# A change to a kernel

A Trainium2 kernel in Tile for eight cores. Each change is traced through the code before it is run; then its result is given, and at the end why.

## The inputs

From the reference program:

~~~python
D_MODEL = 2048
BATCH = 1
SEQ = 512
DEPTH = 1
HEAD_DIM = 128
N_HEADS = D_MODEL // HEAD_DIM
N_HEADS_A = N_HEADS // 2
N_HEADS_B = N_HEADS - N_HEADS_A
WIDTH_A = N_HEADS_A * HEAD_DIM
WIDTH_B = N_HEADS_B * HEAD_DIM
DIL_CONFIGS = ((128, 1), (512, 4), (2048, 16))
DIL_BLOCK = 128
NSA_KV_GROUPS = 2
NSA_HPG = N_HEADS_B // NSA_KV_GROUPS
KV_WIDTH_B = NSA_KV_GROUPS * HEAD_DIM
CMP_BLOCK = 32
CMP_STRIDE = 16
CMP_HIDDEN = 2 * HEAD_DIM
SEL_BLOCK = 64
SEL_TOP_N = 16
SEL_FORCED_LOCAL = 2
SEL_Q_CHUNK = 64
FORCE_BONUS = 1.0e3
WIN_SIZE = 512
WIN_BLOCK = 128
N_GATES = 3
FFN_HIDDEN = -(-(8 * D_MODEL) // (3 * 256)) * 256
RMS_EPS = 1e-6
NEG_INF = -1e30
COL_SIZES = (WIDTH_A, WIDTH_A, WIDTH_A,
             WIDTH_B,
             KV_WIDTH_B, KV_WIDTH_B,
             KV_WIDTH_B, KV_WIDTH_B,
             KV_WIDTH_B, KV_WIDTH_B,
             N_HEADS_B * N_GATES)
P_IN = sum(COL_SIZES)
kernel_name = "hybrid_dilated_nsa_swiglu_block"
def setup_float32(seed: int = 0) -> dict:
    key = jax.random.key(0)
    ks = jax.random.split(key, 20)
    f32 = jnp.float32
    nrm = lambda k, shape, fan_in: jax.random.normal(k, shape, f32) * (fan_in ** -0.5)
    gain = lambda k, shape: 1.0 + 0.02 * jax.random.normal(k, shape, f32)
    return {
        "x": jax.random.normal(ks[0], (BATCH, SEQ, D_MODEL), f32),
        "norm1_g": gain(ks[1], (DEPTH, D_MODEL)),
        "w_in": nrm(ks[2], (DEPTH, D_MODEL, P_IN), D_MODEL),
        "cmp_pe_k": 0.1 * jax.random.normal(ks[3], (DEPTH, CMP_BLOCK, HEAD_DIM), f32),
        "cmp_w1_k": nrm(ks[4], (DEPTH, CMP_BLOCK * HEAD_DIM, CMP_HIDDEN), CMP_BLOCK * HEAD_DIM),
        "cmp_w2_k": nrm(ks[5], (DEPTH, CMP_HIDDEN, HEAD_DIM), CMP_HIDDEN),
        "cmp_pe_v": 0.1 * jax.random.normal(ks[6], (DEPTH, CMP_BLOCK, HEAD_DIM), f32),
        "cmp_w1_v": nrm(ks[7], (DEPTH, CMP_BLOCK * HEAD_DIM, CMP_HIDDEN), CMP_BLOCK * HEAD_DIM),
        "cmp_w2_v": nrm(ks[8], (DEPTH, CMP_HIDDEN, HEAD_DIM), CMP_HIDDEN),
        "grp_norm_a": gain(ks[9], (DEPTH, WIDTH_A)),
        "grp_norm_b": gain(ks[10], (DEPTH, WIDTH_B)),
        "w_out": nrm(ks[11], (DEPTH, WIDTH_A + WIDTH_B, D_MODEL), WIDTH_A + WIDTH_B),
        "norm2_g": gain(ks[12], (DEPTH, D_MODEL)),
        "w_gate": nrm(ks[13], (DEPTH, D_MODEL, FFN_HIDDEN), D_MODEL),
        "w_up": nrm(ks[14], (DEPTH, D_MODEL, FFN_HIDDEN), D_MODEL),
        "w_down": nrm(ks[15], (DEPTH, FFN_HIDDEN, D_MODEL), FFN_HIDDEN),
        "final_g": gain(ks[16], (D_MODEL,)),
    }
def setup_float32(seed=0):
    import zlib
    import numpy as np
    out = dict(_drawn_inputs(seed))
    spreads = {}
    factors = {'norm1_g': 2.71,
     'cmp_pe_k': 8.0,
     'grp_norm_a': 15.389,
     'grp_norm_b': 15.802,
     'norm2_g': 5.2,
     'final_g': 8.433,
     'cmp_pe_v': 3.109}
    for name, (base, spread) in spreads.items():
        noise = np.random.default_rng([zlib.crc32(name.encode()), seed]).standard_normal(out[name].shape)
        drawn = base * np.exp(spread * noise) if base else spread * noise
        out[name] = __import__('jax').numpy.asarray(drawn.astype(out[name].dtype))
    for name, factor in factors.items():
        out[name] = (out[name] * factor).astype(out[name].dtype)
    return out
def setup_inputs():
    return {k: jnp.asarray(v).astype(jnp.bfloat16) for k, v in setup_float32(0).items()}
~~~

## The kernel

This version passes the check below.

~~~python
import numpy as np
import concourse.bass as bass
from concourse import mybir
from concourse.libnrt import (
    PhysicalAddress,
    get_dma_mask_from_physical,
    logical_to_physical_core_id,
)
BF = mybir.dt.bfloat16
F32 = mybir.dt.float32
ACTF = mybir.ActivationFunctionType
ALU = mybir.AluOpType
AX = mybir.AxisListType
S, D, HD = 512, 2048, 128
FF = 5632
FC = FF // 8
NODE = 128
NEG = -1e30
EPS = 1e-6
SCALE = 1.0 / float(np.sqrt(128.0))
C8 = ("core_a", "core_b", "hbm")
def input_shard_spec():
    return {
        "w_gate": (None, None, C8),
        "w_up": (None, None, C8),
        "w_down": (None, C8, None),
        "w_out": (None, None, C8),
        "norm2_g": (None, C8),
        "grp_norm_a": (None, C8),
        "grp_norm_b": (None, C8),
    }
def _tables():
    i = np.arange(1, 17, dtype=np.float64)
    slopes = np.exp2(-8.0 * i / 16).astype(np.float32).astype(np.float64)
    sa, sb = slopes[0::2], slopes[1::2]
    p = np.arange(128)[:, None]
    j = np.arange(512)[None, :]
    d = p + 384 - j
    mult = ((d >= 0) & (d <= 128)).astype(int) + ((d >= 0) & (d % 4 == 0)) + ((d >= 0) & (d % 16 == 0))
    lnm = np.where(mult > 0, np.log(np.maximum(mult, 1)), 0.0)
    t = np.arange(512).reshape(4, 128).T[:, :, None]
    c = np.arange(31)[None, None, :]
    rel = t - (16 * c + 31)
    out = np.zeros((8, 128, 1024 + 124), np.float32)
    for r in range(8):
        out[r, :, 0:512] = np.where(mult > 0, -sa[r] * d + lnm, NEG)
        out[r, :, 512:1024] = np.where(d >= 0, -sb[r] * d, NEG)
        out[r, :, 1024:] = np.where(rel >= 0, -sb[r] * rel, NEG).reshape(128, 124)
    return out
def _plan(node_parity, dests, count):
    phys_of = [logical_to_physical_core_id(lg, node_parity, trn_type="TRN2") for lg in range(NODE)]
    progs = {}
    for lg, ps in enumerate(phys_of):
        taken, writes = 0, []
        for rank in dests(lg % 8):
            pd = phys_of[lg - lg % 8 + rank]
            free = get_dma_mask_from_physical(ps, pd) & ~taken
            mine = [e for e in range(16) if free >> e & 1][:count]
            assert len(mine) == count
            eng = sum(1 << e for e in mine)
            taken |= eng
            writes.append((pd, eng))
        progs[ps] = (lg % 8, writes)
    return progs
def _group(rank):
    return [rank - rank % 4 + i for i in range(4)]
def _send(tc, cc, sem, dests, count, pieces_of_rank):
    plans = {}
    for arm in tc.SwitchCoreId([mybir.EngineType.Pool], n=4 * NODE):
        par = arm.node_id_4 & 1
        if par not in plans:
            plans[par] = _plan(par, dests, count)
        rank, writes = plans[par][arm.pa.phys]
        trs = []
        for pd, eng in writes:
            pa = PhysicalAddress.from_phys(pd)
            pieces = [
                ([src], [bass.Dst(dst, rid=pa.rid, pnc=pa.pnc, write_sem=sem.sem)])
                for src, dst in pieces_of_rank(rank)
            ]
            trs.append(bass.RemoteDMATransfer(dma_engine_mask=eng, pieces=pieces))
        cc.remote_dma_fused(trs)
def _group_send(tc, cc, sem, pieces_of_rank):
    _send(tc, cc, sem, _group, 4, pieces_of_rank)
def _pair_send(tc, cc, sem, flip, pieces_of_rank):
    _send(tc, cc, sem, lambda rank: [rank ^ flip], 8, pieces_of_rank)
def kernel(tc, ins, outs):
    nc = tc.nc
    out = outs[0]
    pid = nc.partition_id()
    r4 = pid % 4
    G8 = [list(range(8))]
    v, s, g, te = nc.vector, nc.scalar, nc.gpsimd, nc.tensor
    tabs_d = nc.inline_tensor(_tables(), "biastabs")
    ident_d = nc.inline_tensor(np.eye(128, dtype=np.float32), "ident32")
    bo = (np.kron(np.eye(16), np.ones((8, 8))) / D).astype(np.float32)
    sel8_d = nc.inline_tensor(np.tile(np.eye(8, dtype=np.float32), (1, 16)), "sel8")
    blk_d = nc.inline_tensor(bo, "blockones")
    with (
        tc.sbuf_pool(name="cst", bufs=1) as cst,
        tc.sbuf_pool(name="ovl", bufs=1) as ovl,
        tc.sbuf_pool(name="wk", bufs=3) as wk,
        tc.sbuf_pool(name="wp", bufs=8) as wp,
        tc.sbuf_pool(name="wn", bufs=5) as wn,
        tc.psum_pool(name="pmm", bufs=2) as pmm,
        tc.psum_pool(name="psc", bufs=2) as psc,
        tc.psum_pool(name="ptp", bufs=2) as ptp,
        tc.psum_pool(name="pac", bufs=2) as pac,
    ):
        T = lambda name, shape, dt=BF: cst.tile(shape, dt, name=name)
        O = lambda name, shape, off, dt=BF: ovl.tile(shape, dt, name=name, offset=off)
        xt = [O(f"xt{i}", [128, 1024], 40960 + 2048 * i) for i in range(4)]
        ident = T("ident", [128, 128], F32)
        identb = T("identb", [128, 128])
        ones32 = T("ones32", [128, 128], F32)
        vec1, vecs = T("vec1", [8, 128]), T("vecs", [128, 128])
        wkv, wqb, wka, wqa, wva = [O(nm, [128, 8, 256], 4096 * i) for i, nm in enumerate(("wkv", "wqb", "wka", "wqa", "wva"))]
        wvs = O("wvs", [128, 8, 134], 20480)
        tabs = T("tabs", [128, 1148], F32)
        w1k, w1v = O("w1k", [128, 8, 256], 57344), O("w1v", [128, 8, 256], 61440)
        w2k, w2v = T("w2k", [128, 2, 128]), T("w2v", [128, 2, 128])
        wo = T("wo", [128, 16, 256])
        wga = [O("wga0", [128, 4, 768], 40960)] + [T(f"wga{i}", [128, 4, 768]) for i in range(1, 4)]
        wgb = [O("wgb0", [128, 4, 640], 47104)] + [T(f"wgb{i}", [128, 4, 640]) for i in (1, 2)] + [O("wgb3", [128, 4, 640], 71680)]
        wdn = O("wdn", [128, 6, D], 0)
        xown = T("xown", [128, 4, 256])
        gf = O("gf", [128, 256], 64768)
        gf8 = O("gf8", [8, 256], 63488)
        sel8 = O("sel8", [8, 128], 64000, F32)
        sel8b = O("sel8b", [8, 128], 64512)
        blk = T("blk", [128, 128], F32)
        x2 = ins["x"][0]
        w_in = ins["w_in"][0].rearrange("(k p) c -> p k c", p=128)
        sy = nc.sync
        flow = []
        def ld(dst, src, depth=4):
            inst = sy.dma_start(out=dst, in_=src)
            if len(flow) >= depth:
                tc.add_manual_dep(
                    inst.ins,
                    flow[-depth].ins.name,
                    mybir.DependencyInfo(mybir.DependencyClass.Sync, mybir.DependencyReason.DATA),
                    reason="bounded prefetch queue",
                )
            flow.append(inst)
        hi3 = (r4 + 1) // 4
        m1, m4 = pid % 2, pid // 4
        bsel = (m1 + m4) % 2
        r2 = r4 // 2
        pr = pid // 2
        def wcol(dst, off, n, step=8):
            for k in range(0, 8, step):
                ld(dst[:, k : k + step, :], w_in[:, bass.ds(bsel * 8 + k, step), bass.ds(off, n)])
        def ldx(i):
            ld(xt[i][:], x2[128 * i : 128 * i + 128, bass.ds(bsel * 1024, 1024)])
        ldx(0)
        s.dma_start(out=ident[:], in_=ident_d[:, :])
        g.memset(vecs[:], 0.0)
        ld(vec1[:], ins["norm1_g"][0].rearrange("(k p) -> k p", p=128)[bass.ds(bsel * 8, 8), :])
        for i in range(1, 4):
            ldx(i)
        s.dma_start(out=vecs[0:2, :], in_=ins["norm2_g"][0].rearrange("(k p) -> k p", p=128))
        s.dma_start(out=vecs[2:3, :], in_=ins["grp_norm_a"][0:1, :])
        s.dma_start(out=vecs[3:4, :], in_=ins["grp_norm_b"][0:1, :])
        s.dma_start(out=vecs[32:64, :], in_=ins["cmp_pe_k"][0])
        s.dma_start(out=vecs[64:96, :], in_=ins["cmp_pe_v"][0])
        wcol(wkv, r4 * 256 + hi3 * 256 + 4096, 256, 4)
        wcol(wqb, pr * 256 + 3072, 256, 4)
        wcol(wvs[:, :, 0:128], r2 * 512 + m4 * 128 + 4864, 128)
        wcol(wvs[:, :, 128:134], pr * 6 + 5632, 6)
        wcol(wka, pr * 256 + 1024, 256, 4)
        ld(tabs[:, 512:1148], tabs_d[bass.ds(pid, 1), :, 512:1148].squeeze(0))
        wcol(wqa, pr * 256, 256, 4)
        wcol(wva, pr * 256 + 2048, 256, 4)
        for w1, nm in ((w1k, "cmp_w1_k"), (w1v, "cmp_w1_v")):
            w1d = ins[nm][0].rearrange("(l p) c -> p l c", p=128)
            for l in (0, 4):
                ld(w1[:, l : l + 4, :], w1d[:, bass.ds(r4 * 8 + l, 4), :], 3)
        ld(tabs[:, 0:512], tabs_d[bass.ds(pid, 1), :, 0:512].squeeze(0), 3)
        for w2, nm in ((w2k, "cmp_w2_k"), (w2v, "cmp_w2_v")):
            ld(w2[:], ins[nm][0].rearrange("(j p) c -> p j c", p=128), 3)
        wov = ins["w_out"][0].rearrange("(k p) c -> p k c", p=128)
        for k in (8, 12, 0, 4):
            ld(wo[:, k : k + 4, :], wov[:, k : k + 4, :], 3)
        ld(xown[:], x2.rearrange("(i p) c -> p i c", p=128)[:, :, bass.ds(pid * 256, 256)], 3)
        ld(blk[:], blk_d[:, :])
        gfv = ins["final_g"].rearrange("(f n) -> f n", f=8)
        ld(gf8[:], gfv)
        ld(sel8[:], sel8_d[:, :])
        def late_loads():
            wgv = ins["w_gate"][0].rearrange("(k p) c -> p k c", p=128)
            wuv = ins["w_up"][0].rearrange("(k p) c -> p k c", p=128)
            for k in range(0, 16, 2):
                w, m = wga[k // 4], k % 4
                ld(w[:, m : m + 2, 0:384], wgv[:, k : k + 2, 0:384], 3)
                ld(w[:, m : m + 2, 384:768], wuv[:, k : k + 2, 0:384], 3)
            for q in range(4):
                ks = slice(4 * q, 4 * q + 4)
                ld(wgb[q][:, :, 0:320], wgv[:, ks, 384:704], 2)
                ld(wgb[q][:, :, 320:384], wuv[:, ks, 640:704], 2)
                ld(wgb[q][:, :, 384:640], wuv[:, ks, 384:640], 2)
            wdv = ins["w_down"][0]
            for j in range(5):
                for c in range(0, D, 1024):
                    ld(wdn[:, j, c : c + 1024], wdv[128 * j : 128 * j + 128, c : c + 1024], 2)
            ld(wdn[0:64, 5, :], wdv[640:704, :], 2)
        v.tensor_copy(identb[:], ident[:])
        v.memset(ones32[:], 1.0)
        mhalf = T("mhalf", [128, 8], F32)
        v.memset(mhalf[:], -0.5)
        onesb = T("onesb", [128, 4])
        v.memset(onesb[:], 0.0)
        v.memset(onesb[:, 0:1], 1.0)
        v.memset(onesb[:, 3:4], 1.0)
        sel16 = T("sel16", [16, 2])
        v.tensor_copy(sel16[:, :], ident[0:16, 0:16].rearrange("p (r a) -> p a r", a=2)[:, :, 0])
        for r in range(1, 8):
            v.tensor_tensor(sel16[:], sel16[:], ident[0:16, 2 * r : 2 * r + 2], op=ALU.add)
        vps = ptp.tile([128, 1024], BF, tag="tp")
        te.transpose(vps[:, 0:8], vec1[:], identb[0:8, 0:8])
        g1c = T("g1c", [128, 8], F32)
        v.tensor_copy(g1c[:], vps[:, 0:8])
        vc = T("vc", [128, 128], F32)
        kT = [T(f"kT{t}", [128, 528]) for t in range(4)]
        vS, vW = T("vS", [128, 4, 128]), T("vW", [128, 4, 128])
        hpr = T("hpr", [128, 4, 124], F32)
        oall = [[T(f"oall{h}{a}", [128, 8, 256]) for a in range(2)] for h in range(2)]
        ssall = [T(f"ssall{h}", [16, 256]) for h in range(2)]
        hall = [T(f"hall{h}", [128, 16, 256]) for h in range(2)]
        s2all = [T(f"s2all{h}", [128, 8, 2], F32) for h in range(2)]
        hxr = [T(f"hxr{h}", [128, 2, 256]) for h in range(2)]
        prec = [oall[h][a] for h in range(2) for a in range(2)]
        fall = [hall[i // 2][:, 8 * (i % 2) : 8 * (i % 2) + 8, :] for i in range(4)]
        R = lambda name, shape, off, dt=BF: O(name, shape, 32768 + off, dt)
        rkv, rqb, rka, rqa = [R(nm, [128, 512], o) for nm, o in (("rkv", 0), ("rqb", 1024), ("rka", 3072), ("rqa", 4096))]
        rvs, rva = R("rvs", [128, 268], 2048), R("rva", [128, 4, 128], 5120)
        rssq = R("rssq", [128, 4], 2688, F32)
        pkv, pqb = O("pkv", [128, 2, 512], 49152), O("pqb", [128, 2, 512], 53760)
        pka, pqa = O("pka", [128, 2, 512], 71680), O("pqa", [128, 2, 512], 73728)
        pva = R("pva", [128, 2, 4, 128], 6144)
        pvs = O("pvs", [128, 2, 4, 67], 55808)
        pairs = [rkv, rqb, rka, rqa, rvs, rva, rssq]
        shared = pairs + kT + [vS, vW, hpr] + oall[0] + oall[1] + ssall + hall + s2all + hxr
        with tc.collective(replica_groups=G8, shared_outs=[b[:] for b in shared], sems=32) as cc:
            sems = list(cc.sems)
            def take():
                return sems.pop(0)
            def bcast(dst, src, **kw):
                sem = take()
                n = cc.remote_dma_broadcast_einops(dst, src, remote_sem=sem, **kw)
                cc.wait_inc(sem, n, acquire=[dst])
            def rsqrt_cols(dst, src, mul, n):
                tmp = wk.tile([128, 8], F32, tag="rsq")
                if mul is None:
                    v.tensor_scalar(tmp[:, 0:n], src, EPS, None, op0=ALU.add)
                else:
                    v.tensor_scalar(tmp[:, 0:n], src, mul, EPS, op0=ALU.mult, op1=ALU.add)
                g.tensor_tensor(dst, tmp[:, 0:n], mhalf[:, 0:n], op=ALU.pow)
            def bcast_cols(dst, cols, n):
                ps = ptp.tile([128, 512], F32, tag="tp")
                for i in range(n):
                    dg = wk.tile([128, 128], F32, tag="dg32")
                    v.tensor_scalar(dg[:], ident[:], cols[:, i : i + 1], None, op0=ALU.mult)
                    te.matmul(ps[:, 128 * i : 128 * i + 128], ones32[:], dg[:], start=True, stop=True)
                v.tensor_copy(dst, ps[:, 0 : 128 * n])
            xT = O("xT", [128, 8, S], 24576)
            ssq = T("ssq", [128, 4], F32)
            rstd = T("rstd", [128, 4], F32)
            rbc = T("rbc", [128, S], F32)
            junk = O("junk", [128, 1024], 65536)
            junk2 = T("junk2", [128, 256])
            kvT = O("kvT", [128, S], 52224)
            kaT, qaT, qbT = T("kaT", [128, S]), T("qaT", [128, S]), T("qbT", [128, S])
            vA = T("vA", [128, 4, 128])
            vsw = O("vsw", [128, 4, 64], 53248)
            gates = T("gates", [128, 4, 3], F32)
            def in_norm(h):
                for i in (2 * h, 2 * h + 1):
                    s.activation(junk[:], xt[i][:], ACTF.Square, accum_out=ssq[:, i : i + 1])
                    ps = ptp.tile([128, 8, 128], BF, tag="tp")
                    for k in range(8):
                        te.transpose(ps[:, k, :], xt[i][:, 128 * k : 128 * k + 128], identb[:])
                    v.tensor_tensor(
                        xT[:, :, 128 * i : 128 * i + 128], ps[:], g1c[:].unsqueeze(2).to_broadcast([128, 8, 128]), op=ALU.mult
                    )
            def pair(flip, pieces, acq):
                sem = take()
                _pair_send(tc, cc, sem, flip, pieces)
                cc.wait_inc(sem, 8, acquire=acq, expected_ns=2500)
            def send_ssq():
                pair(1, lambda rank: [(ssq[:], rssq[:])], [rssq[:]])
            def in_rsq():
                st = wk.tile([128, 4], F32, tag="ro")
                v.tensor_tensor(st[:], ssq[:], rssq[:], op=ALU.add)
                rsqrt_cols(rstd[:], st[:], 1.0 / D, 4)
            def in_bc():
                bcast_cols(rbc[:], rstd[:], 4)
            def part_mm(w, h):
                ps = pmm.tile([128, 512], F32, tag="mm")
                for m in range(2):
                    for k in range(8):
                        te.matmul(
                            ps[:, 256 * m : 256 * m + 256], w[:, k, 128 * m : 128 * m + 128], xT[:, k, 256 * h : 256 * h + 256],
                            start=k == 0, stop=k == 7,
                        )
                return ps[:].rearrange("p (m t) -> p m t", m=2)
            def part_copy(ps, part, h):
                s.copy(part[:, :, 256 * h : 256 * h + 256], ps)
            def part_scale(ps, part, h, scl=1.0):
                hs = slice(256 * h, 256 * h + 256)
                v.scalar_tensor_tensor(
                    part[:, :, hs], ps, scl, rbc[:, hs].unsqueeze(1).to_broadcast([128, 2, 256]), op0=ALU.mult, op1=ALU.mult
                )
            def own(part, m, lo, n):
                return part[:].rearrange("p m t -> p (m t)")[:, bass.ds(m * 512 + lo, n)]
            def send_kvp():
                pair(4, lambda rank: [(pkv[:, 1 - rank // 4, :], rkv[:])], [rkv[:]])
            def kv_sum():
                v.tensor_tensor(kvT[:], own(pkv, m4, 0, 512), rkv[:], op=ALU.add)
                v.tensor_tensor(kvT[:], kvT[:], rbc[:], op=ALU.mult)
            def send_qb():
                pair(1, lambda rank: [(pqb[:, 1 - rank % 2, :], rqb[:])], [rqb[:]])
            def qb_sum():
                v.tensor_tensor(qbT[:], own(pqb, m1, 0, 512), rqb[:], op=ALU.add)
            def send_a(h):
                hs, hi = slice(256 * h, 256 * h + 256), slice(2 * h, 2 * h + 2)
                def pieces(rank):
                    m = 1 - rank % 2
                    return [
                        (pka[:, m, hs], rka[:, hs]),
                        (pqa[:, m, hs], rqa[:, hs]),
                        (pva[:, m, hi, :].rearrange("p i d -> p (i d)"), rva[:, hi, :].rearrange("p i d -> p (i d)")),
                    ]
                pair(1, pieces, [rka[:, hs], rqa[:, hs], rva[:, hi, :]])
            def a_sum(h):
                hs, hi = slice(256 * h, 256 * h + 256), slice(2 * h, 2 * h + 2)
                v.tensor_tensor(kaT[:, hs], own(pka, m1, 256 * h, 256), rka[:, hs], op=ALU.add)
                v.tensor_tensor(qaT[:, hs], own(pqa, m1, 256 * h, 256), rqa[:, hs], op=ALU.add)
            def va_sum(h):
                hi = slice(2 * h, 2 * h + 2)
                pv = pva[:].rearrange("p m i d -> p (m i d)")[:, bass.ds(m1 * 512 + 256 * h, 256)]
                v.tensor_tensor(
                    vA[:, hi, :].rearrange("p i d -> p (i d)"), pv, rva[:, hi, :].rearrange("p i d -> p (i d)"), op=ALU.add
                )
            def tok(h):
                ps = pmm.tile([128, 512], F32, tag="mm")
                for ii in range(2):
                    i = 2 * h + ii
                    for k in range(8):
                        te.matmul(ps[:, 134 * ii : 134 * ii + 134], xT[:, k, 128 * i : 128 * i + 128], wvs[:, k, :], start=k == 0, stop=k == 7)
                for ii in range(2):
                    i = 2 * h + ii
                    o = 134 * ii
                    s.copy(pvs[:, :, i, 0:64], ps[:, o : o + 128].rearrange("p (m c) -> p m c", m=2))
                    s.copy(pvs[:, :, i, 64:67], ps[:, o + 128 : o + 134].rearrange("p (m c) -> p m c", m=2))
            def send_vsp():
                pair(1, lambda rank: [(pvs[:, 1 - rank % 2, :, :].rearrange("p i c -> p (i c)"), rvs[:])], [rvs[:]])
            def vs_sum():
                st = wk.tile([128, 4, 67], F32, tag="vst")
                flat = st[:].rearrange("p i c -> p (i c)")
                v.tensor_tensor(flat, pvs[:].rearrange("p m i c -> p (m i c)")[:, bass.ds(m1 * 268, 268)], rvs[:], op=ALU.add)
                v.tensor_tensor(st[:], st[:], rstd[:].unsqueeze(2).to_broadcast([128, 4, 67]), op=ALU.mult)
                v.tensor_copy(vsw[:], st[:, :, 0:64])
                gt = wk.tile([128, 4, 3], F32, tag="gt")
                s.activation(gt[:], st[:, :, 64:67], ACTF.Tanh, scale=0.5)
                v.tensor_scalar(gates[:], gt[:], 0.5, 0.5, op0=ALU.mult, op1=ALU.add)
            def va(h):
                ps = pmm.tile([128, 512], F32, tag="mm")
                for ii in range(2):
                    i = 2 * h + ii
                    for k in range(8):
                        te.matmul(
                            ps[:, 256 * ii : 256 * ii + 256], xT[:, k, 128 * i : 128 * i + 128], wva[:, k, :], start=k == 0, stop=k == 7
                        )
                for ii in range(2):
                    i = 2 * h + ii
                    s.activation(
                        pva[:, :, i, :], ps[:, 256 * ii : 256 * ii + 256].rearrange("p (m d) -> p m d", m=2),
                        ACTF.Copy, scale=rstd[:, i : i + 1],
                    )
            def vec_cols():
                vps2 = ptp.tile([128, 1024], BF, tag="tp")
                te.transpose(vps2[:, 0:128], vecs[:], identb[:])
                v.tensor_copy(vc[:], vps2[:, 0:128])
            def send_kv():
                sem = take()
                _group_send(tc, cc, sem, lambda rank: [(kvT[:], kT[rank % 4][:, 0:S])])
                cc.wait_inc(sem, 16, acquire=[t[:, 0:S] for t in kT], expected_ns=2500)
            def send_vs():
                sem = take()
                def pieces(rank):
                    r = rank % 4
                    dst, c = (vS, vW)[r // 2], 64 * (r % 2)
                    return [(vsw[:, i, :], dst[:, i, c : c + 64]) for i in range(4)]
                _group_send(tc, cc, sem, pieces)
                cc.wait_inc(sem, 16, acquire=[vS[:], vW[:]], expected_ns=2500)
            kcmp = T("kcmp", [128, 31])
            vcmp = T("vcmp", [31, 128])
            hh = T("hh", [128, 2, 2, 31])
            kp = T("kp", [128, 2, 8, 31])
            def compress_pe():
                for t in range(2):
                    src = kT[t][:, bass.ds(r4 * 8, 496)].rearrange("p (c l) -> p l c", l=16)[:, 0:8, :]
                    pe = vc[:, bass.ds(r4 * 8 + 32 + 32 * t, 8)].unsqueeze(2).to_broadcast([128, 8, 31])
                    v.tensor_tensor(kp[:, t, :, :], src, pe, op=ALU.add)
            def compress1():
                ps = pac.tile([128, 512], F32, tag="acc")
                for t, w1 in enumerate((w1k, w1v)):
                    for j in range(2):
                        o = (2 * t + j) * 31
                        for l in range(8):
                            te.matmul(ps[:, o : o + 31], w1[:, l, 128 * j : 128 * j + 128], kp[:, t, l, :], start=l == 0, stop=l == 7)
                return ps
            def compress_send(ps):
                hs = O("hs", [128, 124], 70656, F32)
                v.tensor_copy(hs[:], ps[:, 0:124])
                sem = take()
                _group_send(tc, cc, sem, lambda rank: [(hs[:], hpr[:, rank % 4, :])])
                cc.wait_inc(sem, 16, acquire=[hpr[:]], expected_ns=2500)
            def compress2():
                hx = O("hx", [128, 124], 70144, F32)
                v.tensor_reduce(hx[:], hpr[:].rearrange("p r f -> p f r"), axis=AX.X, op=ALU.add)
                th = O("th", [128, 124], 71168, F32)
                s.activation(th[:], hx[:], ACTF.Tanh, scale=0.5)
                return hx, th
            def compress3(hx, th):
                v.tensor_scalar(th[:], th[:], 0.5, 0.5, op0=ALU.mult, op1=ALU.add)
                v.tensor_tensor(hh[:].rearrange("p t j c -> p (t j c)"), hx[:], th[:], op=ALU.mult)
                ps = pac.tile([128, 512], F32, tag="acc")
                for j in range(2):
                    te.matmul(ps[:, 0:31], w2k[:, j, :], hh[:, 0, j, :], start=j == 0, stop=j == 1)
                for j in range(2):
                    te.matmul(ps[0:31, 128:256], hh[:, 1, j, :], w2v[:, j, :], start=j == 0, stop=j == 1)
                s.copy(kcmp[:], ps[:, 0:31])
                s.copy(vcmp[:], ps[0:31, 128:256])
            def score_of(kind, i):
                qs = slice(128 * i, 128 * i + 128)
                if kind == "C":
                    return 31, qbT[:, qs], kcmp[:], tabs[:, 1024 + 31 * i : 1055 + 31 * i], gates[:, i, 0:1]
                n = 128 * (i + 1)
                qT, kk, t0, gate = {
                    "A": (qaT, kaT, 0, None),
                    "S": (qbT, kT[2], 512, gates[:, i, 1:2]),
                    "W": (qbT, kT[3], 512, gates[:, i, 2:3]),
                }[kind]
                t0 += 384 - 128 * i
                return n, qT[:, qs], kk[:, 0:n], tabs[:, t0 : t0 + n], gate
            def Sc(items):
                sps = psc.tile([128, 512], F32, tag="sc")
                rs = wk.tile([128, 4], F32, tag="rs")
                o, todo, sts = 0, [], []
                for kind, i in items:
                    n, q, k, tab, gate = score_of(kind, i)
                    te.matmul(sps[:, o : o + n], q, k, start=True, stop=True)
                    todo.append((kind, i, n, sps[:, o : o + n], tab, gate))
                    o += n
                for x, (kind, i, n, sp, tab, gate) in enumerate(todo):
                    sb = wk.tile([128, n], F32, tag="sb", name="sb") if n > 31 else wn.tile([128, n], F32, tag="sbs", name="sbs")
                    nm = wn.tile([128, 1], F32, tag="nm")
                    v.tensor_tensor_reduce(sb[:], sp, tab, -1.0, 1e20 if kind == "C" else 3e38, ALU.add, ALU.min, nm[:])
                    pb = wn.tile([128, n], BF, tag="pb" if n > 31 else "pbs")
                    s.activation(pb[:], sb[:], ACTF.Exp, bias=nm[:], scale=-1.0, accum_out=rs[:, x : x + 1])
                    sts.append([kind, i, n, pb, gate])
                return [rs, sts]
            def Dg(grp):
                rs, sts = grp
                m = len(sts)
                if sts[0][0] == "C":
                    v.tensor_scalar(rs[:, 0:m], rs[:, 0:m], 1e-30, None, op0=ALU.max)
                ri = wk.tile([128, 4], F32, tag="ri")
                v.reciprocal(ri[:, 0:m], rs[:, 0:m])
                for x, st in enumerate(sts):
                    dg = wp.tile([128, 128], BF, tag="dgb")
                    if st[4] is None:
                        v.tensor_scalar(dg[:], identb[:], ri[:, x : x + 1], None, op0=ALU.mult)
                    else:
                        v.tensor_scalar(dg[:], identb[:], ri[:, x : x + 1], st[4], op0=ALU.mult, op1=ALU.mult)
                    st.append(dg)
            def P(grp):
                pt = ptp.tile([128, 512], F32, tag="tp")
                ptb = wp.tile([128, 512], BF, tag="ptb")
                o = 0
                rows = 128
                for st in grp[1]:
                    kind, i, n, pb, gate, dg = st
                    if kind == "C":
                        rows, n = 31, 128
                        te.matmul(pt[0:31, o : o + 128], pb[:], dg[:], start=True, stop=True)
                    else:
                        for kb in range(i + 1):
                            te.matmul(
                                pt[:, o + 128 * kb : o + 128 * kb + 128], pb[:, 128 * kb : 128 * kb + 128], dg[:], start=True, stop=True
                            )
                    st.append(ptb[0:rows, o : o + n])
                    o += n
                return ptb[0:rows, 0:o], pt[0:rows, 0:o]
            def Pa(grp):
                d, x = P(grp)
                s.copy(d, x)
            def Pv(grp):
                d, x = P(grp)
                v.tensor_copy(d, x)
            def V(sts, defer=False):
                ops = pac.tile([128, 512], F32, tag="acc")
                o = ops[:, 0:128]
                mm = []
                for kind, i, n, pb, gate, dg, ptb in sts:
                    if kind == "C":
                        mm.append((vcmp[:], ptb))
                    else:
                        vt = {"A": vA, "S": vS, "W": vW}[kind]
                        for kb in range(i + 1):
                            mm.append((vt[:, kb, :], ptb[:, 128 * kb : 128 * kb + 128]))
                for j, (l, r) in enumerate(mm):
                    te.matmul(o, l, r, start=j == 0, stop=j == len(mm) - 1)
                kind, i = sts[0][0:2]
                h, a = i // 2, 0 if kind == "A" else 1
                cs = slice(128 * (i % 2), 128 * (i % 2) + 128)
                def evac():
                    s.activation(osq[h][a][:, cs], o, ACTF.Square)
                    v.tensor_scalar(osend[h][a][:, cs], o, vc[:, 2 + a : 3 + a], None, op0=ALU.mult)
                if defer:
                    return evac
                evac()
            hres = [O(f"hres{h}", [128, 2, 256], 65536, F32) for h in range(2)]
            osend = [[O(f"osend{h}{a}", [128, 256], 52224 + 1024 * h + 512 * a) for a in range(2)] for h in range(2)]
            sssend = [T(f"sssend{h}", [2, 256]) for h in range(2)]
            hsend = [O(f"hsend{h}", [128, 2, 256], 54272 + 1024 * h) for h in range(2)]
            s2send = [T(f"s2send{h}", [128, 2], F32) for h in range(2)]
            osq = [[O(f"osq{h}{a}", [128, 256], 56320 + 512 * a) for a in range(2)] for h in range(2)]
            def send_o(h, a):
                bcast(oall[h][a][:], osend[h][a][:], repeat="R p f -> S p R f")
            def send_ss(h):
                ps = pac.tile([128, 512], F32, tag="acc")
                for a in range(2):
                    te.matmul(ps[0:2, 0:256], onesb[:, 2 * a : 2 * a + 2], osq[h][a][:], start=a == 0, stop=a == 1)
                s.copy(sssend[h][:], ps[0:2, 0:256])
                bcast(ssall[h][:], sssend[h][:], repeat="R a f -> S (R a) f")
            def out_rsq(h):
                pss = psc.tile([128, 512], F32, tag="sc")
                for ii in range(2):
                    cs = slice(128 * ii, 128 * ii + 128)
                    te.matmul(pss[:, 2 * ii : 2 * ii + 2], ssall[h][:, cs], sel16[:], start=True, stop=True)
                ro = wk.tile([128, 4], F32, tag="ro")
                rsqrt_cols(ro[:], pss[:, 0:4], 1.0 / 1024, 4)
                return ro
            def out_mm(h, a):
                ps = pmm.tile([128, 512], F32, tag="mm")
                for ii in range(2):
                    cs = slice(128 * ii, 128 * ii + 128)
                    po = ps[:, 256 * ii : 256 * ii + 256]
                    for r in range(8):
                        te.matmul(po, oall[h][a][:, r, cs], wo[:, 8 * a + r, :], start=r == 0, stop=r == 7)
                return ps
            def out_b(h, a, ps, ro):
                for ii in range(2):
                    i = 2 * h + ii
                    v.scalar_tensor_tensor(
                        hres[h][:, ii, :], ps[:, 256 * ii : 256 * ii + 256], ro[:, 2 * ii + a : 2 * ii + a + 1], xown[:, i, :],
                        op0=ALU.mult, op1=ALU.add,
                    )
            def out_a(h, a, ps, ro):
                hb = O(f"hb{h}", [128, 2, 256], 67584 + 1024 * h)
                for ii in range(2):
                    v.scalar_tensor_tensor(
                        hb[:, ii, :], ps[:, 256 * ii : 256 * ii + 256], ro[:, 2 * ii + a : 2 * ii + a + 1], hres[h][:, ii, :],
                        op0=ALU.mult, op1=ALU.add,
                    )
                return hb
            def out_send(h, hb):
                pt = ptp.tile([128, 2, 2, 128], BF, tag="tp")
                for ii in range(2):
                    for j in range(2):
                        te.transpose(pt[:, j, ii, :], hb[:, ii, 128 * j : 128 * j + 128], identb[:])
                for j in range(2):
                    v.tensor_scalar(hsend[h][:, j, :], pt[:, j, :, :].rearrange("p a b -> p (a b)"), vc[:, j : j + 1], None, op0=ALU.mult)
                bcast(hall[h][:].rearrange("p (r a) f -> p r a f", a=2), hsend[h][:], repeat="R p a f -> S p R a f")
                for ii in range(2):
                    s.activation(junk2[:], hb[:, ii, :], ACTF.Square, accum_out=s2send[h][:, ii : ii + 1])
                bcast(s2all[h][:], s2send[h][:], repeat="R p a -> S p R a")
                bcast(hxr[h][:], hb[:], rearrange="R (S p) i n -> S (p R) i n", sizes={"S": 8, "p": 16})
            actT = O("actT", [128, 6, S], 57344)
            rbt = [None, None]
            def ffn_norm(h):
                s2 = wk.tile([128, 2], F32, tag="s2")
                v.tensor_reduce(s2[:], s2all[h][:].rearrange("p r a -> p a r"), axis=AX.X, op=ALU.add)
                r2 = wk.tile([128, 2], F32, tag="r2")
                rsqrt_cols(r2[:], s2[:], 1.0 / D, 2)
                return r2
            def ffn_bc(h, r2):
                rbt[h] = O(f"rb{h}", [128, 256], 69632 + 1024 * h, F32)
                bcast_cols(rbt[h][:], r2, 2)
            def ffn_half(h):
                hs = slice(256 * h, 256 * h + 256)
                def proj(w4, c0):
                    ps = pmm.tile([128, 512], F32, tag="mm")
                    for k in range(16):
                        te.matmul(ps[:, 0:256], w4[k // 4][:, k % 4, c0 : c0 + 128], hall[h][:, k, :], start=k == 0, stop=k == 15)
                    return ps
                def gate_of(pg, n):
                    gg = wk.tile([128, 256], F32, tag="sb", name="gg")
                    v.tensor_tensor(gg[0:n, :], pg[0:n, 0:256], rbt[h][0:n, :], op=ALU.mult)
                    sg = wk.tile([128, 256], F32, tag="pb", name="sg")
                    s.activation(sg[0:n, :], gg[0:n, :], ACTF.Tanh, scale=0.5)
                    v.scalar_tensor_tensor(gg[0:n, :], sg[0:n, :], 1.0, gg[0:n, :], op0=ALU.add, op1=ALU.mult)
                    return gg
                def act_of(gg, pu, j, n):
                    uu = wp.tile([128, 256], F32, tag="ptb", name="uu")
                    v.scalar_tensor_tensor(uu[0:n, :], pu, 0.5, rbt[h][0:n, :], op0=ALU.mult, op1=ALU.mult)
                    v.tensor_tensor(actT[0:n, j, hs], gg[0:n, :], uu[0:n, :], op=ALU.mult)
                def tile_j(j, r2=None):
                    if j == 5:
                        pg = proj(wgb, 256)
                        gg = gate_of(pg, 64)
                        act_of(gg, pg[64:128, 0:256], 5, 64)
                        return
                    w4, g0, u0 = (wga, 128 * j, 384 + 128 * j) if j < 3 else (wgb, 128 * j - 384, 128 * j)
                    pg = proj(w4, g0)
                    if r2 is not None:
                        ffn_bc(h, r2)
                    gg = gate_of(pg, 128)
                    pu = proj(w4, u0)
                    act_of(gg, pu[:, 0:256], j, 128)
                return tile_j
            def down_cols(i, cs):
                if 0 in cs:
                    pbs[i] = O(f"pbuf{i}", [128, D], 24576 + 4096 * i)
                pb = pbs[i]
                for c in cs:
                    ps = pmm.tile([128, 512], F32, tag="mm")
                    for k in range(6):
                        kk = 128 if k < 5 else 64
                        te.matmul(
                            ps[:], actT[0:kk, k, 128 * i : 128 * i + 128], wdn[0:kk, k, 512 * c : 512 * c + 512],
                            start=k == 0, stop=k == 5,
                        )
                    if c % 2:
                        s.copy(pb[:, 512 * c : 512 * c + 512], ps[:])
                    else:
                        v.tensor_copy(pb[:, 512 * c : 512 * c + 512], ps[:])
            def down_send(i):
                pb = pbs[i]
                bcast(prec[i][:], pb[:], rearrange="R (S p) (f n) -> S (p f) R n", sizes={"S": 8, "p": 16, "f": 8})
            def fin_sum(i):
                ps = psc.tile([128, 512], F32, tag="sc")
                te.matmul(ps[:, 0:256], identb[:], hxr[i // 2][:, i % 2, :], start=True, stop=False)
                for r in range(8):
                    te.matmul(ps[:, 0:256], identb[:], prec[i][:, r, :], start=False, stop=r == 7)
                sq = wk.tile([128, 1], F32, tag="sq")
                s.activation(junk2[:], ps[:, 0:256], ACTF.Square, accum_out=sq[:])
                return ps, sq
            def fin_rms(ps, sq):
                p1 = pac.tile([128, 512], F32, tag="acc")
                te.matmul(p1[:, 0:1], blk[:], sq[:], start=True, stop=True)
                rf = wk.tile([128, 1], F32, tag="rf")
                rsqrt_cols(rf[:], p1[:, 0:1], None, 1)
                return ps, rf
            def fin_out(i, ps, rf):
                fs = O(f"fs{i}", [128, 256], 52224 + 512 * i)
                v.scalar_tensor_tensor(fs[:], ps[:, 0:256], rf[:], gf[:], op0=ALU.mult, op1=ALU.mult)
                bcast(fall[i], fs[:], repeat="R p n -> S p R n")
                ov = out[0, 128 * i : 128 * i + 128, :].rearrange("(r t) (f n) -> t f r n", t=16, f=8)
                sy.dma_start(out=ov, in_=fall[i])
            pbs = {}
            def final_gain():
                gps = ptp.tile([128, 512], F32, tag="tp")
                te.matmul(gps[:, 0:256], sel8b[:], gf8[:], start=True, stop=True)
                v.tensor_copy(gf[:], gps[:, 0:256])
            ET = mybir.EngineType
            with tc.manual_schedule(engines={ET.PE, ET.DVE, ET.Activation, ET.Pool}):
                in_norm(0)
                in_norm(1)
                send_ssq()
                kv0 = part_mm(wkv, 0)
                part_copy(kv0, pkv, 0)
                kv1 = part_mm(wkv, 1)
                part_copy(kv1, pkv, 1)
                in_rsq()
                send_kvp()
                qb0 = part_mm(wqb, 0)
                in_bc()
                part_scale(qb0, pqb, 0, SCALE)
                qb1 = part_mm(wqb, 1)
                part_scale(qb1, pqb, 1, SCALE)
                send_qb()
                kv_sum()
                send_kv()
                tok(0)
                tok(1)
                send_vsp()
                vec_cols()
                ka0 = part_mm(wka, 0)
                part_scale(ka0, pka, 0)
                qb_sum()
                qa0 = part_mm(wqa, 0)
                part_scale(qa0, pqa, 0, SCALE)
                va(0)
                send_a(0)
                b0 = Sc([("S", 0), ("W", 0)])
                b1 = Sc([("S", 1), ("W", 1)])
                compress_pe()
                cps = compress1()
                compress_send(cps)
                vs_sum()
                send_vs()
                Dg(b0)
                Dg(b1)
                ka1 = part_mm(wka, 1)
                part_scale(ka1, pka, 1)
                Pa(b0)
                Pa(b1)
                s2 = Sc([("S", 2)])
                w2_ = Sc([("W", 2)])
                a_sum(0)
                qa1 = part_mm(wqa, 1)
                part_scale(qa1, pqa, 1, SCALE)
                a01 = Sc([("A", 0), ("A", 1)])
                va_sum(0)
                hx, th = compress2()
                va(1)
                send_a(1)
                Dg(a01)
                compress3(hx, th)
                cc_ = Sc([("C", i) for i in range(4)])
                Pv(a01)
                a0, a1 = [[x] for x in a01[1]]
                V(a0)
                V(a1)
                send_o(0, 0)
                Dg(cc_)
                Dg(s2)
                Dg(w2_)
                Pa(cc_)
                cm = cc_[1]
                V(b0[1] + [cm[0]])
                V(b1[1] + [cm[1]])
                send_o(0, 1)
                send_ss(0)
                Pa(s2)
                Pv(w2_)
                a_sum(1)
                va_sum(1)
                late_loads()
                s3 = Sc([("S", 3)])
                w3 = Sc([("W", 3)])
                Dg(s3)
                Dg(w3)
                psa = out_mm(0, 0)
                Pa(s3)
                Pa(w3)
                ro = out_rsq(0)
                psb = out_mm(0, 1)
                out_b(0, 0, psa, ro)
                hb = out_a(0, 1, psb, ro)
                v2 = V(s2[1] + w2_[1] + [cm[2]], True)
                v3 = V(s3[1] + w3[1] + [cm[3]], True)
                out_send(0, hb)
                v2()
                v3()
                send_o(1, 1)
                a2 = Sc([("A", 2)])
                a3 = Sc([("A", 3)])
                Dg(a2)
                Dg(a3)
                Pa(a2)
                Pv(a3)
                V(a2[1])
                V(a3[1])
                send_o(1, 0)
                send_ss(1)
                v.tensor_copy(sel8b[:], sel8[:])
                final_gain()
                r2a = ffn_norm(0)
                gu = ffn_half(0)
                gu(0, r2a)
                gu(1)
                ro = out_rsq(1)
                psb = out_mm(1, 1)
                psa = out_mm(1, 0)
                out_b(1, 1, psb, ro)
                hb = out_a(1, 0, psa, ro)
                gu(2)
                out_send(1, hb)
                gu(3)
                gu(4)
                r2b = ffn_norm(1)
                gu(5)
                gu = ffn_half(1)
                gu(0, r2b)
                for j in range(1, 6):
                    gu(j)
                down_cols(0, (0, 1, 2, 3))
                down_send(0)
                st = None
                for i in range(1, 4):
                    down_cols(i, (0,))
                    if st:
                        fin_out(i - 2, *st)
                    down_cols(i, (1, 2))
                    st = fin_sum(i - 1)
                    down_cols(i, (3,))
                    down_send(i)
                    st = fin_rms(*st)
                fin_out(2, *st)
                fin_out(3, *fin_rms(*fin_sum(3)))
~~~

## The check

Each version is built for the chip and then run in the instruction-level simulator with its race detector on. The run must end, and the outputs must be finite and agree with the reference within bounds. A version can fail by a data race, a semaphore race, a deadlock, NaN or inf, wrong values, a read of memory that it has not written, or a refusal by the build. The simulator fills memory that was never written with NaN and refuses most reads of bytes that still belong to an earlier tile. Tile gives a tile its slot at its first write; tiles of one tag take their slots in the order in which the code first writes them, while other ready work may be reordered; a deadlock over slots is found when the kernel is built. The race detector takes semaphore waits and drains, with what follows from them, as order. Queue order serves between TensorE's matmuls and transposes, except in the row-tile case below; on another engine it does not order a compute instruction's write after an earlier compute instruction's read, whatever the distance. It also counts as data races, when nothing orders them, two engines on one PSUM bank and 32-partition quadrant, reads included; two matmuls from different row tiles of one tiling mode into one bank and quadrant; and two Pool instructions in which different Q7 cores both read or both write the same 16 partitions, the cores being counted from each operand's start partition. A wait on an engine's compute instruction covers its earlier compute instructions. Most reads of SBUF or PSUM bytes last written under another tensor's name are refused, padding included.

## Change 1, to the kernel above

~~~diff
--- before.py
+++ after.py
@@ -259,7 +259,7 @@
             def bcast_cols(dst, cols, n):
                 ps = ptp.tile([128, 512], F32, tag="tp")
                 for i in range(n):
-                    dg = wk.tile([128, 128], F32, tag="dg32")
+                    dg = wn.tile([128, 128], F32, tag="dg32")
                     v.tensor_scalar(dg[:], ident[:], cols[:, i : i + 1], None, op0=ALU.mult)
                     te.matmul(ps[:, 128 * i : 128 * i + 128], ones32[:], dg[:], start=True, stop=True)
                 v.tensor_copy(dst, ps[:, 0 : 128 * n])
@@ -316,8 +316,9 @@
             def send_kvp():
                 pair(4, lambda rank: [(pkv[:, 1 - rank // 4, :], rkv[:])], [rkv[:]])
             def kv_sum():
-                v.tensor_tensor(kvT[:], own(pkv, m4, 0, 512), rkv[:], op=ALU.add)
-                v.tensor_tensor(kvT[:], kvT[:], rbc[:], op=ALU.mult)
+                ps = psc.tile([128, 512], F32, tag="sc")
+                v.tensor_tensor(ps[:], own(pkv, m4, 0, 512), rkv[:], op=ALU.add)
+                v.tensor_tensor(kvT[:], ps[:], rbc[:], op=ALU.mult)
             def send_qb():
                 pair(1, lambda rank: [(pqb[:, 1 - rank % 2, :], rqb[:])], [rqb[:]])
             def qb_sum():
@@ -668,6 +669,8 @@
                 v.tensor_copy(gf[:], gps[:, 0:256])
             ET = mybir.EngineType
             with tc.manual_schedule(engines={ET.PE, ET.DVE, ET.Activation, ET.Pool}):
+                warm = wk.tile([128, 4], F32, tag="ro")
+                s.activation(warm[:], mhalf[:, 0:4], ACTF.Square)
                 in_norm(0)
                 in_norm(1)
                 send_ssq()
@@ -677,69 +680,69 @@
                 part_copy(kv1, pkv, 1)
                 in_rsq()
                 send_kvp()
+                in_bc()
                 qb0 = part_mm(wqb, 0)
-                in_bc()
                 part_scale(qb0, pqb, 0, SCALE)
+                kv_sum()
                 qb1 = part_mm(wqb, 1)
                 part_scale(qb1, pqb, 1, SCALE)
+                send_kv()
                 send_qb()
-                kv_sum()
-                send_kv()
+                vec_cols()
+                ka0 = part_mm(wka, 0)
+                part_scale(ka0, pka, 0)
+                qa0 = part_mm(wqa, 0)
+                part_scale(qa0, pqa, 0, SCALE)
+                qb_sum()
+                compress_pe()
+                b0 = Sc([("S", 0), ("W", 0)])
+                b1 = Sc([("S", 1), ("W", 1)])
+                cps = compress1()
+                compress_send(cps)
+                va(0)
+                send_a(0)
                 tok(0)
                 tok(1)
                 send_vsp()
-                vec_cols()
-                ka0 = part_mm(wka, 0)
-                part_scale(ka0, pka, 0)
-                qb_sum()
-                qa0 = part_mm(wqa, 0)
-                part_scale(qa0, pqa, 0, SCALE)
-                va(0)
-                send_a(0)
-                b0 = Sc([("S", 0), ("W", 0)])
-                b1 = Sc([("S", 1), ("W", 1)])
-                compress_pe()
-                cps = compress1()
-                compress_send(cps)
+                ka1 = part_mm(wka, 1)
+                part_scale(ka1, pka, 1)
+                hx, th = compress2()
+                a_sum(0)
+                va_sum(0)
+                a01 = Sc([("A", 0), ("A", 1)])
+                compress3(hx, th)
+                cc_ = Sc([("C", i) for i in range(4)])
+                Dg(a01)
+                qa1 = part_mm(wqa, 1)
+                part_scale(qa1, pqa, 1, SCALE)
+                Pv(a01)
+                a0, a1 = [[x] for x in a01[1]]
                 vs_sum()
                 send_vs()
-                Dg(b0)
-                Dg(b1)
-                ka1 = part_mm(wka, 1)
-                part_scale(ka1, pka, 1)
-                Pa(b0)
-                Pa(b1)
-                s2 = Sc([("S", 2)])
-                w2_ = Sc([("W", 2)])
-                a_sum(0)
-                qa1 = part_mm(wqa, 1)
-                part_scale(qa1, pqa, 1, SCALE)
-                a01 = Sc([("A", 0), ("A", 1)])
-                va_sum(0)
-                hx, th = compress2()
-                va(1)
-                send_a(1)
-                Dg(a01)
-                compress3(hx, th)
-                cc_ = Sc([("C", i) for i in range(4)])
-                Pv(a01)
-                a0, a1 = [[x] for x in a01[1]]
                 V(a0)
                 V(a1)
                 send_o(0, 0)
+                Dg(b0)
+                Dg(b1)
                 Dg(cc_)
-                Dg(s2)
-                Dg(w2_)
+                va(1)
+                send_a(1)
+                Pa(b0)
+                Pv(b1)
                 Pa(cc_)
+                s2 = Sc([("S", 2)])
+                w2_ = Sc([("W", 2)])
                 cm = cc_[1]
                 V(b0[1] + [cm[0]])
                 V(b1[1] + [cm[1]])
                 send_o(0, 1)
                 send_ss(0)
+                Dg(s2)
+                Dg(w2_)
+                a_sum(1)
+                va_sum(1)
                 Pa(s2)
                 Pv(w2_)
-                a_sum(1)
-                va_sum(1)
                 late_loads()
                 s3 = Sc([("S", 3)])
                 w3 = Sc([("W", 3)])
~~~

### Trace

1. Hunks.
 - `bcast_cols`: tag `dg32` (512 B a slot) moves from `wk` (3 bufs) to `wn` (5 bufs).
 - `kv_sum`: its intermediate becomes an F32 PSUM tile, `psc` tag `sc` (2 bufs).
 - A `warm` tile (`wk` tag `ro`) and a Square are added at the start.
 - The phase order changes. `b0`, `b1`, `a01` and `cc_` are all scored before `Dg(b0)`/`Pa(b0)`, `vs_sum` moves after `Pv(a01)`, and `s2`/`w2_` come later. Tags touched include `pb`, `pbs`, `rs`, `sc`, `tp`, `dgb`.

2. Space. `dg32` goes from 3×512 to 5×512, so +1024 B. Bytes per partition: `cst` about 101,000; `ovl` ends at 71680+5120 = 76,800; `wk` per buffer about 4,480 without `dg32`, times 3 = 13,440; `wn` (128+32+1024+64+512)×5 = 8,800; `wp` (256+1024)×8 = 10,240. The sum is about 210,500 with padding. The Trainium skill gives about 208 KiB usable, 212,992 B. It fits by roughly 2.5 KB.

3. `kv_sum`. VectorE writes fp32 to PSUM, a 4-byte dtype, and then reads one PSUM input with `rbc` from SBUF. At most one PSUM tensor input is used, so it is legal. `in_bc()` now precedes it, so `rbc` is written. The slot is released by the second VectorE instruction, well before `b0` needs it.

4. `warm`. `mhalf` is written by `v.memset(mhalf[:], -0.5)` before this. Nobody reads `warm`, so its `ro` slot is released after the Square. Closed.

5. Sources for the early scores. `b0` reads `qbT`, written by `qb_sum()` just before, and `kT`, acquired in `send_kv`. `compress_pe` reads `vc` after `vec_cols()`. `Dg(b0)` and `Dg(cc_)` read `gates`, and `vs_sum()` still precedes them. `V(b0)` needs `vS`/`vW` from `send_vs`, also earlier. None is read unwritten.

6. Do the `pb` slots suffice? In `Sc`: `pb = wn.tile([128, n], BF, tag="pb" if n > 31 else "pbs")`, with `wn` at `bufs=5`. The first write is the Exp on ScalarE; the last reader is the matmul in `P`. By hand:
 - `b0`: S0 and W0 (n=128) take slots 1, 2.
 - `b1`: S1 and W1 (n=256) take slots 3, 4.
 - `a01`: A0 (n=128) takes slot 5; A1 (n=256) is a sixth tile.
 No `P` has been issued by then. In the old order `Pa(b0)` and `Pa(b1)` came before `s2`, `w2_`, `a01`, so four were live at most.

7. Can anything free a slot for A1? The earliest candidates are the `P(b0)` matmuls on TensorE, then `Pv(b1)`, and A0's own in `Pv(a01)`. Under `tc.manual_schedule(engines={ET.PE, ET.DVE, ET.Activation, ET.Pool})` the order on these engines is the code's.
 - ScalarE: Exp(A1) waits for a `pb` slot. Behind it stand `s.copy(kcmp[:], ...)` and `s.copy(vcmp[:], ...)` of `compress3`.
 - TensorE: after the `compress3` matmuls come those of `cc_`, which read `kcmp`. They wait for the copy stuck behind Exp(A1).
 - `Pv(a01)` and `Pa(b0)` are later still on TensorE.
 The cycle is Exp(A1) → `pb` release by a later `P` → TensorE at `cc_` → `kcmp` copy → Exp(A1). Could `Pv(a01)` free A0's slot first? It stands behind the `cc_` matmuls in the TensorE order, so it cannot.

8. `rs` tag, `wk` with 3 bufs: `b0`, `b1`, `a01` hold three; `cc_` is a fourth. A slot returns at the `reciprocal` in `Dg`. `Dg(a01)` follows the C scores on VectorE, and its reciprocal does not need C's Exp. The C loop on VectorE only fills `sb` and `nm`: four `sbs` tiles in five slots; `nm` has five slots, and with the earlier ones released by their Exps it also fits. Thus `a01`'s `rs` can come back, and this shortage alone closes.

9. Other tags. `sc`: each `sps` is released by its VectorE readers, so two slots rotate. `dgb`: `a01` 2 (released by `Pv(a01)`), then `b0` 2, `b1` 2, `cc_` 4 make 8 of 8. `osq` at 56320 overlaps `pvs` (55808–56880), but `vs_sum` reads it before `V(a0)` writes.

10. Weighing. The sixth `pb` tile against five slots, with its release behind it in fixed order, holds on every schedule. It is met when slots are assigned at build, before any value is computed. The forecast is a deadlock over `pb` slots.

Verdict before the run: it deadlocks (chance of passing: 3 in 100).

### Result

The version deadlocked.

~~~text
concourse.bass_interp.DeadlockException: Deadlock detected!
Tile pb_4238 (needed by I-4239, InstActivation from kernel.py::463) is waiting for a slot of tag 'pb' (without tag= or offset=, a tile's tag is its name) of pool 'wn' (bufs=5); all of that tag's slots are held by pb_2542, pb_2547, pb_2556, pb_2561, pb_4233.
Tile wgb3_156 (needed by I-5498, InstDMACopy from kernel.py::137) is waiting for a slot of tag 'offset=71680 bytes=5120 bufs=1 align_bytes=32' of pool 'ovl' (bufs=1); live tiles on the bytes of that tag's free slots: pka_254, pqa_255.
If the tiles on a line above must be live at the same time, raise bufs= for their tag or give some of them another tag.
If tiles on the same bytes must be live at the same time, give one of them other bytes, for example with offset= or a larger ring window.
Core 0, ins I-4247, InstTensorCopy from kernel.py::435 deadlocked waiting for instruction I-4239, InstActivation from kernel.py::463 to start in instruction I-4247
Core 0, ins I-4248, InstTensorCopy from kernel.py::436 deadlocked waiting for instruction I-4247, InstTensorCopy from kernel.py::435 to start in instruction I-4248
Core 0, ins I-4251, InstMatmult from kernel.py::455 deadlocked waiting for instruction I-4247, InstTensorCopy from kernel.py::435 to complete in instruction I-4251
Core 0, ins I-4252, InstMatmult from kernel.py::455 deadlocked waiting for instruction I-4247, InstTensorCopy from kernel.py::435 to complete in instruction I-4252
Core 0, ins I-4252, InstMatmult from kernel.py::455 deadlocked waiting for instruction I-4251, InstMatmult from kernel.py::455 to start in instruction I-4252
Core 0, ins I-4253, InstMatmult from kernel.py::455 deadlocked waiting for instruction I-4251, InstMatmult from kernel.py::455 to start in instruction I-4253
Core 0, ins I-4254, InstMatmult from kernel.py::455 deadlocked waiting for instruction I-425
~~~

## Trying a fix

Steps 6 and 7 found this. Waiting pb_4238 is A1's; pb_2542, pb_2547, pb_2556, pb_2561 and pb_4233 are S0, W0, S1, W1 and A0. I-4239 is Exp(A1); I-4247 and I-4248 are the kcmp and vcmp copies, and I-4251 is a C score. The wgb3 line is a consequence.

~~~diff
--- before.py
+++ after.py
@@ -460,5 +460,5 @@
                     nm = wn.tile([128, 1], F32, tag="nm")
                     v.tensor_tensor_reduce(sb[:], sp, tab, -1.0, 1e20 if kind == "C" else 3e38, ALU.add, ALU.min, nm[:])
-                    pb = wn.tile([128, n], BF, tag="pb" if n > 31 else "pbs")
+                    pb = (wk if n == 128 else wn).tile([128, n], BF, tag="pb" if n > 31 else "pbs", name="pb")
                     s.activation(pb[:], sb[:], ACTF.Exp, bias=nm[:], scale=-1.0, accum_out=rs[:, x : x + 1])
                     sts.append([kind, i, n, pb, gate])
~~~

S0, W0 and A0 take the three slots that tag pb of wk already has for sg, at no added bytes; S1, W1 and A1 take three of five in wn. Later groups hold at most four there, and sg comes long after the last 128-wide reader. The risks are the fourth rs tile, which needs the reciprocal of Dg(a01) to free a slot, and the space total, still some 2.5 KB short of full. Both look closed. Chance of passing: 85 in 100.

The patched version passed the check.

The pass confirms that the three `wk` slots for S0, W0 and A0 break the `pb` cycle, and that the fourth `rs` tile and the space total hold; it does not show a chip run, as the patched version had none. The patch cures the fault for the check and keeps the new phase order. What it gives up is separate slots: the 128-wide `pb` tiles now share those of `sg`, which is first written after their last readers.

## Why change 1 failed

A tile takes its slot at its first write and frees it after its last use, and `manual_schedule` keeps each engine that it names in the code's order; both rules come from Tile. Before the change, `Pa(b0)` and `Pa(b1)` stood before `s2`, `w2_` and `a01`, so at most four `pb` tiles were live in five slots.

On a chip. The build stops while the instructions are being ordered, so no program exists and nothing reaches a chip.

The trace in hindsight. The forecast was right. Step 6 decided it with "A1 (n=256) is a sixth tile", and step 7 gave the cycle. Step 7 has one false phrase: "The earliest candidates are the `P(b0)` matmuls on TensorE". In the new order `Pv(a01)` comes first, then `Pa(b0)` and `Pv(b1)`; all stand behind the `cc_` matmuls, so the finding holds. The space total of step 2 recounts to 210,432 bytes. The patched version needs the same bytes, and its pass settles the doubt about space. It also settles the `rs` shortage of step 8, the `dgb` count of step 9 and the early reads of step 5.

To carry over. When a phase order under `manual_schedule` is changed so that more tiles of a tag are written before the readers that free their slots, count the live tiles of each tag from first write to last use against its `bufs`. Then follow, through the fixed engine orders and the data dependencies between engines, whether every instruction that could release a slot stands behind the waiting one.
